# A change to a kernel

A Trainium2 kernel in Tile. Each change is traced through the code before it is run; then its result is given, and at the end why.

## The inputs

From the reference program:

~~~python
D_MODEL = 1024
BATCH = 1
SEQ = 256
DEPTH = 2
FOX_HEADS = 4
FOX_HEAD_DIM = 64
MOBA_HEADS = 4
MOBA_HEAD_DIM = 64
MOBA_BLOCK = 256
MOBA_TOPK = 3
MOBA_Q_CHUNK = 32
MLA_HEADS = 8
MLA_NOPE_DIM = 64
MLA_ROPE_DIM = 32
MLA_V_DIM = 64
MLA_Q_RANK = 256
MLA_KV_RANK = 128
ROPE_THETA = 10000.0
T5_BUCKETS = 32
T5_MAX_DISTANCE = 128
Q_BLOCK = 128
D_FF = -(-8 * D_MODEL // (3 * 256)) * 256
RMS_EPS = 1e-6
FOX_W = FOX_HEADS * FOX_HEAD_DIM
MOBA_W = MOBA_HEADS * MOBA_HEAD_DIM
MLA_W = MLA_HEADS * MLA_V_DIM
MIX_WIDTH = FOX_W + MOBA_W + MLA_W
IN_SIZES = (FOX_W, FOX_W, FOX_W, FOX_HEADS, MOBA_W, MOBA_W, MOBA_W, MLA_Q_RANK, MLA_KV_RANK, MLA_ROPE_DIM)
IN_WIDTH = 3 * FOX_W + FOX_HEADS + 3 * MOBA_W + MLA_Q_RANK + MLA_KV_RANK + MLA_ROPE_DIM
kernel_name = 'hybrid_fox_moba_mla_block'
_drawn_inputs = setup_inputs
def setup_inputs(seed: int = 0) -> dict:
    key = jax.random.key(seed)
    ks = jax.random.split(key, 20)
    f32 = jnp.float32
    def nrm(k, shape, scale):
        return jax.random.normal(k, shape, f32) * scale
    def gain(k, shape):
        return 1.0 + 0.1 * jax.random.normal(k, shape, f32)
    L = DEPTH
    return {
        'x': nrm(ks[0], (BATCH, SEQ, D_MODEL), 1.0),
        'c': nrm(ks[1], (BATCH, D_MODEL), 1.0),
        't5_table': nrm(ks[2], (T5_BUCKETS, MOBA_HEADS), 0.5),
        'w_ada': nrm(ks[3], (L, D_MODEL, 6 * D_MODEL), D_MODEL ** -0.5),
        'b_ada': nrm(ks[4], (L, 6 * D_MODEL), 0.02),
        'g_mix_pre': gain(ks[5], (L, D_MODEL)),
        'g_mix_post': gain(ks[6], (L, D_MODEL)),
        'w_in': nrm(ks[7], (L, D_MODEL, IN_WIDTH), D_MODEL ** -0.5),
        'b_forget': 2.0 + 0.5 * jax.random.normal(ks[8], (L, FOX_HEADS), f32),
        'g_q_lat': gain(ks[9], (L, MLA_Q_RANK)),
        'w_uq': nrm(ks[10], (L, MLA_Q_RANK, MLA_HEADS * (MLA_NOPE_DIM + MLA_ROPE_DIM)), MLA_Q_RANK ** -0.5),
        'g_kv_lat': gain(ks[11], (L, MLA_KV_RANK)),
        'w_ukv': nrm(ks[12], (L, MLA_KV_RANK, MLA_HEADS * (MLA_NOPE_DIM + MLA_V_DIM)), MLA_KV_RANK ** -0.5),
        'g_group': gain(ks[13], (L, MIX_WIDTH)),
        'w_out': nrm(ks[14], (L, MIX_WIDTH, D_MODEL), MIX_WIDTH ** -0.5),
        'g_ffn_pre': gain(ks[15], (L, D_MODEL)),
        'g_ffn_post': gain(ks[16], (L, D_MODEL)),
        'w_gate_up': nrm(ks[17], (L, D_MODEL, 2 * D_FF), D_MODEL ** -0.5),
        'w_down': nrm(ks[18], (L, D_FF, D_MODEL), D_FF ** -0.5),
    }
def setup_inputs(seed=0):
    import zlib
    import numpy as np
    out = dict(_drawn_inputs(seed))
    spreads = {}
    factors = {'g_q_lat': 3.483}
    for name, (base, spread) in spreads.items():
        noise = np.random.default_rng([zlib.crc32(name.encode()), seed]).standard_normal(out[name].shape)
        drawn = base * np.exp(spread * noise) if base else spread * noise
        out[name] = __import__('jax').numpy.asarray(drawn.astype(out[name].dtype))
    for name, factor in factors.items():
        out[name] = (out[name] * factor).astype(out[name].dtype)
    return out
~~~

## The kernel

This version passes the check below.

~~~python
import math
from contextlib import ExitStack
import concourse.bass as bass
import concourse.tile as tile
from concourse import mybir
from concourse._compat import with_exitstack
F32 = mybir.dt.float32
F32R = mybir.dt.float32r
AF = mybir.ActivationFunctionType
ALU = mybir.AluOpType
P = 128
L = 2
D = 1024
S = 256
KC = D // P
FF = 2816
NF = FF // P
EPS = 1e-6
NEG = -1.0e30
QSCALE = 96 ** -0.5
LOOKAHEAD = 3
LAG = 3
HEADF = 3
@with_exitstack
def block_kernel(ctx, tc, A, out):
    nc = tc.nc
    PE, DVE, ACT, POOL, SP = nc.tensor, nc.vector, nc.scalar, nc.gpsimd, nc.sync
    const = ctx.enter_context(tc.tile_pool(name="const", bufs=1))
    wpool = ctx.enter_context(tc.tile_pool(name="wpool", bufs=4))
    act = ctx.enter_context(tc.tile_pool(name="act", bufs=1))
    wk = ctx.enter_context(tc.tile_pool(name="wk", bufs=2))
    dram = ctx.enter_context(tc.tile_pool(name="dram", bufs=1, space=bass.MemoryType.DRAM))
    psum = ctx.enter_context(tc.tile_pool(name="psum", bufs=2, space=bass.MemoryType.PSUM))
    def pa(name, n=512):
        return psum.tile([P, n], F32, tag="pa", bufs=4, name=name)
    def pg(name, n=512):
        return psum.tile([P, n], F32, tag="pg", bufs=2, name=name)
    def pm(name, n=512):
        return psum.tile([P, n], F32, tag="pm", bufs=2, name=name)
    def mixer_order(l):
        va = [("a" if l == 0 else "b", l, j) for j in range(4)]
        vv = [("v1", l, 0), ("v1", l, 1), ("vm", l, 0)]
        o = va + vv if l == 0 else vv + va
        o += [("uq", l, 0), ("ukv", l, 0), ("qk", l, 0), ("qk", l, 1)]
        return o + [("out", l, j) for j in (2, 3, 0, 1)]
    def ffn_order(l):
        o = []
        for f in range(NF):
            o.append(("gu", l, f))
            if f % 2 == 1 and LAG <= f:
                o.append(("dn", l, (f - LAG) // 2))
        done = [j for k, _, j in o if k == "dn"]
        return o + [("dn", l, j) for j in range(len(done), NF // 2)]
    order = []
    for l in range(L):
        order += mixer_order(l) + ffn_order(l)
    where = {k: i for i, k in enumerate(order)}
    width = {"a": (896, 2), "v1": (876, 2), "ukv": (1024, 1)}
    ready = {}
    state = {"n": 0}
    def split(dst_h, dst_l, src):
        ACT.activation(dst_h, src, AF.Copy)
        DVE.tensor_tensor(dst_l, src, dst_h.bitcast(F32), op=ALU.subtract)
    def prep(key):
        kind, l, j = key
        step, nh = width.get(kind, (1024, 2))
        if kind == "v1" and j == 1:
            step, nh = 584, 1
        if kind == "b" and j == 1:
            nh = 1
        raw = wpool.tile([P, 2048], F32, tag="raw", bufs=3, name="raw_" + kind)
        src = A["w_" + kind]
        if kind == "v1":
            src = src[l, :, j * 1752:j * 1752 + step * nh]
        elif kind == "b":
            o = (0, 2048, 3072, 5120)[j]
            src = src[:, o:o + step * nh]
        else:
            src = src[j] if kind == "a" else src[l, j]
        SP.dma_start(raw[:, :step * nh], src)
        parts = []
        for u in range(nh):
            wh = wpool.tile([P, 1024], F32R, tag="wh", bufs=6, name="wh")
            wl = wpool.tile([P, 1024], F32R, tag="wl", bufs=6, name="wl")
            split(wh[:, :step], wl[:, :step], raw[:, u * step:(u + 1) * step])
            parts.append((wh[:, :step], wl[:, :step]))
        ready[key] = parts
    def weights(key):
        i = where[key]
        while state["n"] <= min(i + LOOKAHEAD, len(order) - 1):
            prep(order[state["n"]])
            state["n"] += 1
        return ready.pop(key)
    def mm3(ps, w, x, start, stop):
        PE.matmul(ps, w[0], x[1], start=start, stop=False)
        PE.matmul(ps, w[0], x[0], start=False, stop=False)
        PE.matmul(ps, w[1], x[0], start=False, stop=stop)
    def mm3t(ps, x, w, start, stop):
        PE.matmul(ps, x[1], w[0], start=start, stop=False)
        PE.matmul(ps, x[0], w[0], start=False, stop=False)
        PE.matmul(ps, x[0], w[1], start=False, stop=stop)
    first_set = ACT.preload_act_table_set("natural_log_exp_and_others")
    c_sb = const.tile([P, KC], F32, name="c_sb")
    SP.dma_start(c_sb, A["c"])
    x = const.tile([P, 2, D], F32, name="x")
    for t in range(2):
        ACT.dma_start(x[:, t, :], A["x"][:, t, :])
    consts = {}
    for n, w in (("ident", 128), ("tri", 128), ("mask", 256), ("qtab", 256), ("ktab", 128),
                 ("sel", 128), ("ones", 128)):
        consts[n] = const.tile([P, w], F32, name=n)
        ACT.dma_start(consts[n], A["k_" + n])
    ident, tri, mask, qtab, ktab, sel, ones = (consts[n] for n in (
        "ident", "tri", "mask", "qtab", "ktab", "sel", "ones"))
    cols = const.tile([P, L, 59], F32, name="cols")
    ACT.dma_start(cols, A["cols"])
    bfor = const.tile([P, L, 4], F32, name="bfor")
    ACT.dma_start(bfor, A["b_forget"][None, :, :].to_broadcast([P, L, 4]))
    mhalf = const.tile([P, 1], F32, name="mhalf")
    POOL.memset(mhalf, -0.5)
    zf = wk.tile([P, P], F32, tag="kt", bufs=2, name="zf")
    POOL.memset(zf, 0.0)
    zero = const.tile([P, P], F32R, name="zero")
    POOL.tensor_copy(zero, zf)
    epsc = const.tile([P, 1], F32, name="epsc")
    POOL.memset(epsc, EPS)
    ce = wk.tile([P, KC], F32, tag="ce", bufs=1, name="ce")
    ACT.activation(ce, c_sb, AF.Exp, scale=-1.0)
    DVE.tensor_scalar(ce, ce, 1.0, None, op0=ALU.add)
    cr = wk.tile([P, KC], F32, tag="cr", bufs=1, name="cr")
    DVE.reciprocal(cr, ce)
    DVE.tensor_tensor(cr, cr, c_sb, op=ALU.mult)
    crep = const.tile([P, KC, 32], F32, name="crep")
    DVE.tensor_copy(crep, cr[:, :, None].to_broadcast([P, KC, 32]))
    mobab = const.tile([P, 4, S], F32, name="mobab")
    def t5_bias():
        tab = wk.tile([32, 4], F32, tag="tab", bufs=1, name="tab")
        ACT.dma_start(tab, A["t5_table"])
        oneh = wk.tile([32, 512], F32, tag="xn", bufs=2, name="oneh")
        ACT.dma_start(oneh, A["k_onehot"])
        far = wk.tile([P, 512], F32, tag="xn", bufs=2, name="far")
        ACT.dma_start(far, A["k_far"][None, :].to_broadcast([P, 512]))
        scr = dram.tile([P, 4, 512], F32, name="scr")
        for h in range(4):
            tp = pg("tp")
            PE.matmul(tp, tab[:, h:h + 1].to_broadcast([32, P]), oneh, start=True, stop=True)
            band = wk.tile([P, 512], F32, tag="bg", bufs=2, name="band")
            DVE.tensor_tensor(band, tp, far, op=ALU.add)
            ACT.dma_start(scr[:, h, :], band)
        base = scr[:, :, :]
        toep = bass.AP(base.tensor, base.offset + 127, [[2047, P], [512, 4], [1, S]])
        ACT.dma_start(mobab, toep)
    def ada_chunk(l, j):
        raw = wpool.tile([P, KC, 256], F32, tag="ada", bufs=2, name="adaw")
        SP.dma_start(raw, A["w_ada"][l, j].rearrange("p (k c) -> p k c", k=KC))
        ps = pm("adap", 256)
        for kc in range(KC):
            g = kc % 4
            PE.matmul(ps[32 * g:32 * g + 32, :], crep[:, kc, :], raw[:, kc, :],
                      start=kc < 4, stop=kc >= 4, tile_position=(0, 32 * g))
        sb = wk.tile([P, 256], F32, tag="adasb", bufs=2, name="adasb")
        ACT.activation(sb, ps, AF.Copy)
        return sb
    def ada_scale(l, which, AB, kc):
        sb = ada_chunk(l, (0 if which == 0 else 12) + kc)
        ps = pm("adac", 256)
        for u in range(2):
            PE.transpose(ps[:, u * P:(u + 1) * P], sb[:, u * P:(u + 1) * P], ident)
        ab = AB[:, kc, :]
        DVE.tensor_reduce(ab, ps.rearrange("p (u g r) -> p u g r", u=2, g=4)[:, :, :, 0], op=ALU.add,
                          axis=mybir.AxisListType.X)
        o = which * 16 + 2 * kc
        DVE.tensor_tensor(ab, ab, cols[:, l, o:o + 2], op=ALU.add)
        gcol = 32 + which * 8 + kc
        DVE.scalar_tensor_tensor(ab[:, 1:2], ab[:, 1:2], 1.0, cols[:, l, gcol:gcol + 1],
                                 op0=ALU.add, op1=ALU.mult)
    def ada_gate(l, which, GP, j):
        sb = ada_chunk(l, (8 if which == 0 else 20) + j)
        ps = pm("adag", 256)
        PE.matmul(ps, sel, sb, start=True, stop=True)
        sl = slice(j * 256, (j + 1) * 256)
        bg = wk.tile([P, 2, 256], F32, tag="bg", bufs=2, name="bg")
        SP.dma_start(bg, A["bgate"][l, which, :, sl][None, :, :].to_broadcast([P, 2, 256]))
        DVE.tensor_tensor(GP[:, sl], ps, bg[:, 0, :], op=ALU.add)
        DVE.tensor_tensor(GP[:, sl], GP[:, sl], bg[:, 1, :], op=ALU.mult)
    ABs, GPs = {}, {}
    def gate_step(l, which, j):
        if j == 0:
            GPs[l, which] = act.tile([P, D], F32, tag="gp", bufs=1, name=f"gp{l}{which}")
        ada_gate(l, which, GPs[l, which], j)
    def scale_step(l, which, kc):
        if kc == 0:
            ABs[l, which] = act.tile([P, KC, 2], F32, tag="ab", bufs=3, name=f"ab{l}{which}")
        ada_scale(l, which, ABs[l, which], kc)
    def rstd_of(ms, extra=0.0):
        r = wk.tile([P, 1], F32, tag="rs1", bufs=4, name="rs1")
        DVE.tensor_scalar(r, ms, extra, EPS, op0=ALU.add, op1=ALU.add)
        POOL.tensor_tensor(r, r, mhalf, op=ALU.pow)
        return r
    def normed(t):
        ss = wk.tile([P, 1], F32, tag="ss", bufs=4, name="ss")
        xn = wk.tile([P, D], F32, tag="xn", bufs=2, name="xn")
        ACT.activation(xn, x[:, t, :], AF.Square, scale=1.0 / 32, accum_out=ss)
        r = rstd_of(ss)
        for n in range(2):
            sl = slice(n * 512, (n + 1) * 512)
            DVE.tensor_scalar(xn[:, sl], x[:, t, sl], r, None, op0=ALU.mult)
        return xn
    def modulate(dH, dL, src, ab):
        n = src.shape[-1]
        v = wk.tile([P, S], F32, tag="hv", bufs=2, name="hv")[:, :n]
        ACT.activation(v, src, AF.Identity, bias=ab[:, 0:1], scale=ab[:, 1:2])
        DVE.tensor_copy(dH, v)
        DVE.tensor_tensor(dL, v, dH.bitcast(F32), op=ALU.subtract)
    def pre_norm(AB, hH, hL, t):
        xn = normed(t)
        ts_ = slice(t * P, (t + 1) * P)
        for half in range(2):
            tp = pm("xT")
            for q in range(4):
                kc = half * 4 + q
                PE.transpose(tp[:, q * P:(q + 1) * P], xn[:, kc * P:(kc + 1) * P], ident)
            for q in range(4):
                kc = half * 4 + q
                modulate(hH[:, kc, ts_], hL[:, kc, ts_], tp[:, q * P:(q + 1) * P], AB[:, kc, :])
    def new_h(name):
        hH = act.tile([P, KC, S], F32R, tag="hH", bufs=1, name=name + "H")
        hL = act.tile([P, KC, S], F32R, tag="hL", bufs=1, name=name + "L")
        return hH, hL
    def post_norm(y, GP, t):
        s2 = wk.tile([P, 2], F32, tag="s2", bufs=4, name="s2")
        yg = wk.tile([P, D], F32, tag="xn", bufs=2, name="yg")
        junk = wk.tile([P, D], F32, tag="xn", bufs=2, name="junk2")
        for n in range(2):
            sl = slice(n * 512, (n + 1) * 512)
            ACT.activation(junk[:, sl], y[n], AF.Square, scale=1.0 / 32, accum_out=s2[:, n:n + 1])
            DVE.tensor_tensor(yg[:, sl], y[n], GP[:, sl], op=ALU.mult)
        r = rstd_of(s2[:, 0:1], s2[:, 1:2])
        for n in range(2):
            sl = slice(n * 512, (n + 1) * 512)
            DVE.scalar_tensor_tensor(x[:, t, sl], yg[:, sl], r, x[:, t, sl], op0=ALU.mult, op1=ALU.add)
    def rstd_bc(sq, n, name, after=None):
        ps = pm("st", S)
        PE.matmul(ps, ones, sq, start=True, stop=True)
        t = wk.tile([P, S], F32, tag="lnv", bufs=2, name=name)
        i = ACT.activation(t, ps, AF.Ln, bias=epsc, scale=1.0 / n)
        ACT.activation(t, t, AF.Exp, scale=-0.5)
        if after is not None:
            order_after(i, after)
        return t
    def order_after(inst, first):
        tc.add_manual_dep(inst.ins, first.ins.name,
                          mybir.DependencyInfo(mybir.DependencyClass.NoSync, mybir.DependencyReason.DATA),
                          reason="activation tables")
    def softmax(s, b0, b1):
        e = wk.tile([P, 384], F32, tag="e", bufs=3, name="e")
        mx = wk.tile([P, 2], F32, tag="mx", bufs=4, name="mx")
        DVE.tensor_tensor_reduce(out=e[:, 0:P], in0=s[:, 0:P], in1=b0, op0=ALU.add, op1=ALU.max,
                                 scale=1.0, scalar=-3.0e38, accum_out=mx[:, 0:1])
        DVE.tensor_tensor_reduce(out=e[:, P:3 * P], in0=s[:, P:3 * P], in1=b1, op0=ALU.add, op1=ALU.max,
                                 scale=1.0, scalar=-3.0e38, accum_out=mx[:, 1:2])
        nm = wk.tile([P, 2], F32, tag="nm", bufs=4, name="nm")
        DVE.tensor_scalar(nm, mx, -1.0, None, op0=ALU.mult)
        sm = wk.tile([P, 2], F32, tag="sm", bufs=4, name="sm")
        ACT.activation(e[:, 0:P], e[:, 0:P], AF.Exp, bias=nm[:, 0:1], accum_out=sm[:, 0:1])
        ACT.activation(e[:, P:3 * P], e[:, P:3 * P], AF.Exp, bias=nm[:, 1:2], accum_out=sm[:, 1:2])
        ri = wk.tile([P, 2], F32, tag="ri", bufs=4, name="ri")
        DVE.reciprocal(ri, sm)
        DVE.tensor_scalar(e[:, 0:P], e[:, 0:P], ri[:, 0:1], None, op0=ALU.mult)
        DVE.tensor_scalar(e[:, P:3 * P], e[:, P:3 * P], ri[:, 1:2], None, op0=ALU.mult)
        return e
    def pv(e, o, lo, v0, v1):
        pt = pg("pt")
        for i in range(3):
            PE.transpose(pt[:, i * P:(i + 1) * P], e[:, i * P:(i + 1) * P], ident)
        pts = wk.tile([P, 384], F32, tag="pts", bufs=2, name="pts")
        ACT.activation(pts, pt[:, :384], AF.Copy)
        tp = (0, lo)
        PE.matmul(o[lo:lo + 64, 0:P], v0, pts[:, 0:P], start=True, stop=True, tile_position=tp)
        PE.matmul(o[lo:lo + 64, P:S], v0, pts[:, P:S], start=True, stop=False, tile_position=tp)
        PE.matmul(o[lo:lo + 64, P:S], v1, pts[:, S:384], start=False, stop=True, tile_position=tp)
    def scores(s, q, k, tp):
        kw = {} if tp is None else {"tile_position": tp}
        PE.matmul(s[:, 0:P], q[:, 0:P], k[:, 0:P], start=True, stop=True, **kw)
        PE.matmul(s[:, P:3 * P], q[:, P:S], k, start=True, stop=True, **kw)
    def group(l, kc0, n, pairs, oH, oL, name, fill):
        oT = wk.tile([P, len(pairs), S], F32, tag=f"oT{len(pairs)}", bufs=1, name=name)
        acc = wk.tile([P, S], F32, tag="sq", bufs=3, name="acc")
        for j, f in enumerate(pairs):
            o = pm("o", S)
            f(o)
            DVE.tensor_copy(oT[:, j, :], o)
            sq = acc if j == 0 else wk.tile([P, S], F32, tag="sq", bufs=3, name="osq")
            ACT.activation(sq, o, AF.Square)
            if j:
                DVE.tensor_tensor(acc, acc, sq, op=ALU.add)
            fill()
        r = rstd_bc(acc, n, name + "r")
        for j in range(len(pairs)):
            gc = cols[:, l, 51 + kc0 + j:52 + kc0 + j]
            v = wk.tile([P, S], F32, tag="ov", bufs=2, name="ov")
            DVE.scalar_tensor_tensor(v, oT[:, j, :], gc, r, op0=ALU.mult, op1=ALU.mult)
            split(oH[:, kc0 + j, :], oL[:, kc0 + j, :], v)
    def fproj(ps, w, h):
        wh, wl = (t.rearrange("p (k c) -> p k c", k=KC) for t in w)
        for kc in range(KC):
            mm3(ps, (wh[:, kc, :], wl[:, kc, :]), (h[0][:, kc, :], h[1][:, kc, :]), kc == 0, kc == KC - 1)
    def values(l):
        w1 = []
        for j, ns in ((0, (3, 3)), (1, (2,))):
            for part, n in zip(weights(("v1", l, j)), ns):
                for q in range(n):
                    w1.append(tuple(t[:, q * 292:(q + 1) * 292] for t in part))
        w2 = []
        for part in weights(("vm", l, 0)):
            for q in range(4):
                w2.append(tuple(t[:, q * 256:(q + 1) * 256] for t in part))
        return w1, w2
    def value_proj(w, h, t):
        n = w[0][0].shape[-1]
        ps = pa("vps")
        ts_ = slice(t * P, (t + 1) * P)
        for kc in range(KC):
            mm3t(ps[:, :n], (h[0][:, kc, ts_], h[1][:, kc, ts_]), w[kc], kc == 0, kc == KC - 1)
        return ps
    def mixer(l, h, prepare, fill, after):
        cq, ckv, qf, kf = None, None, None, None
        vf = act.tile([P, 2, 256], F32, tag="vf", name="vf")
        vm = act.tile([P, 2, 256], F32, tag="vm", name="vm")
        z = act.tile([P, 2, 4], F32, tag="z", name="z")
        kt = [None, None]
        def after_v1(ps, t):
            ACT.activation(vf[:, t, :], ps[:, 0:256], AF.Copy)
            DVE.tensor_tensor(z[:, t, :], ps[:, 256:260], bfor[:, l, :], op=ALU.add)
            ka = wk.tile([P, 2, 32], F32, tag="ka", bufs=2, name="ka")
            DVE.tensor_tensor(ka[:, 0, :], ps[:, 260:292], ktab[:, t * 64:t * 64 + 32], op=ALU.mult)
            DVE.tensor_tensor(ka[:, 1, 0:16], ps[:, 276:292], ktab[:, t * 64 + 32:t * 64 + 48], op=ALU.mult)
            DVE.tensor_tensor(ka[:, 1, 16:32], ps[:, 260:276], ktab[:, t * 64 + 48:t * 64 + 64], op=ALU.mult)
            kt[t] = wk.tile([P, 4, 32], F32, tag="kt", bufs=2, name="kt")
            DVE.tensor_tensor(kt[t], ka[:, 0:1, :].to_broadcast([P, 4, 32]),
                              ka[:, 1:2, :].to_broadcast([P, 4, 32]), op=ALU.add)
        def after_vm(ps, t):
            ACT.activation(vm[:, t, :], ps[:, 0:256], AF.Copy)
        def phase_v(ts):
            w1, w2 = vw
            for t in ts:
                after_v1(value_proj(w1, h, t), t)
                after_vm(value_proj(w2, h, t), t)
        def phase_a():
            ps = [pa(n) for n in ("cq", "ckv", "qf", "kf")]
            slots = [(ps[0], 0), (ps[0], 1), (ps[1], 0), (ps[2], 0), (ps[2], 1), (ps[3], 0), (ps[3], 1)]
            for kc in range(KC):
                prepare(kc)
                if kc % 2 == 0:
                    w = weights(("a", l, kc // 2))
                wh, wl = w[kc % 2]
                if kc == 0:
                    for i in (0, 2, 3):
                        PE.matmul(ps[i], zero, wh[:, 0:512], start=True, stop=False)
                for i, (b, u) in enumerate(slots):
                    c = slice(i * P, (i + 1) * P)
                    mm3(b[:, u * S:(u + 1) * S], (wh[:, c], wl[:, c]), (h[0][:, kc, :], h[1][:, kc, :]),
                        kc == 0 and b is ps[1], kc == KC - 1 and b is ps[1])
                if kc == KC - 1:
                    for i in (0, 2, 3):
                        PE.matmul(ps[i], zero, wh[:, 0:512], start=False, stop=True)
            return ps
        def phase_f():
            ps = [pa(n) for n in ("cq", "ckv", "qf", "kf")]
            for j, n in enumerate((2, 1, 2, 2)):
                w = weights(("b", l, j))
                for u in range(n):
                    fproj(ps[j][:, u * S:(u + 1) * S], w[u], h)
            return ps
        if l == 0:
            cq, ckv, qf, kf = phase_a()
        else:
            vw = values(l)
            for t in range(2):
                prepare(t)
                phase_v([t])
            cq, ckv, qf, kf = phase_f()
        acc = wk.tile([P, S], F32, tag="sq", bufs=3, name="acq")
        sq = wk.tile([P, S], F32, tag="sq", bufs=3, name="scq")
        ACT.activation(acc, cq[:, 0:S], AF.Square)
        ACT.activation(sq, cq[:, S:2 * S], AF.Square)
        DVE.tensor_tensor(acc, acc, sq, op=ALU.add)
        sqk = wk.tile([P, S], F32, tag="sq", bufs=3, name="sqk")
        ACT.activation(sqk, ckv[:, 0:S], AF.Square)
        rk = rstd_bc(sqk, 128, "rk", after)
        kvH = act.tile([P, S], F32R, tag="kvH", name="kvH")
        kvL = act.tile([P, S], F32R, tag="kvL", name="kvL")
        v = wk.tile([P, S], F32, tag="ov", bufs=2, name="ckvn")
        DVE.scalar_tensor_tensor(v, ckv[:, 0:S], cols[:, l, 50:51], rk, op0=ALU.mult, op1=ALU.mult)
        split(kvH, kvL, v)
        cqH = act.tile([P, 2, S], F32R, tag="cqH", name="cqH")
        cqL = act.tile([P, 2, S], F32R, tag="cqL", name="cqL")
        for u in range(2):
            v = wk.tile([P, S], F32, tag="ov", bufs=2, name="cqv")
            DVE.tensor_scalar(v, cq[:, u * S:(u + 1) * S], cols[:, l, 48 + u:49 + u], None, op0=ALU.mult)
            split(cqH[:, u, :], cqL[:, u, :], v)
        rq = rstd_bc(acc, 256, "rq", after)
        qt = act.tile([P, S], F32, tag="qt", name="qt")
        DVE.tensor_tensor(qt, qtab, rq, op=ALU.mult)
        def qk_out(ps, i, j):
            t = act.tile([P, 2, S], F32, tag=f"qk{i}{j}", name=f"qk{i}{j}")
            ACT.activation(t, ps.rearrange("p (u s) -> p u s", u=2), AF.Copy, scale=0.125 if j == 0 else 1.0)
            return t
        qkf = [qk_out(qf, 0, 0), qk_out(kf, 0, 1)]
        if l == 0:
            vw = values(l)
            phase_v(range(2))
        kx = act.tile([P, 8, S], F32, tag="kx", name="kx")
        kp = pm("kp", S)
        for t in range(2):
            PE.transpose(kp[:, t * P:(t + 1) * P], kt[t].rearrange("p a b -> p (a b)"), ident)
        for b in range(2):
            ACT.activation(kx[64:P, 2 * b:2 * b + 2, :], kp[64:P, None, :].to_broadcast([64, 2, S]), AF.Copy)
        za = wk.tile([P, 2, 4], F32, tag="za", bufs=1, name="za")
        i0 = ACT.activation(za, z, AF.Abs)
        i1 = ACT.activation(za, za, AF.Exp, scale=-1.0)
        if after is not None:
            order_after(i1, after)
        ACT.activation(za, za, AF.Ln, bias=1.0)
        DVE.tensor_scalar(z, z, -1.0, 0.0, op0=ALU.mult, op1=ALU.max)
        nl = act.tile([P, 2, 4], F32, tag="nl", name="nl")
        DVE.tensor_tensor(nl, z, za, op=ALU.add)
        gq = pm("gq", 8)
        PE.matmul(gq[:, 0:4], tri, nl[:, 0, :], start=True, stop=True)
        PE.matmul(gq[:, 4:8], ones, nl[:, 0, :], start=True, stop=False)
        PE.matmul(gq[:, 4:8], tri, nl[:, 1, :], start=False, stop=True)
        gqs = act.tile([P, 8], F32, tag="gqs", name="gqs")
        DVE.tensor_copy(gqs, gq)
        foxb = act.tile([P, 4, 384], F32, tag="foxb", name="foxb")
        for hd in range(4):
            gk = pm("gk", S)
            n0 = nl[:, 0, hd:hd + 1].to_broadcast([P, P])
            n1 = nl[:, 1, hd:hd + 1].to_broadcast([P, P])
            PE.matmul(gk[:, 0:P], n0, tri, start=True, stop=True)
            PE.matmul(gk[:, P:S], n0, ones, start=True, stop=False)
            PE.matmul(gk[:, P:S], n1, tri, start=False, stop=True)
            DVE.scalar_tensor_tensor(foxb[:, hd, 0:P], gk[:, 0:P], gqs[:, hd:hd + 1], mask[:, P:S],
                                     op0=ALU.subtract, op1=ALU.add)
            DVE.scalar_tensor_tensor(foxb[:, hd, P:384], gk, gqs[:, 4 + hd:5 + hd], mask,
                                     op0=ALU.subtract, op1=ALU.add)
        wuq = weights(("uq", l, 0))
        wukv = weights(("ukv", l, 0))[0]
        vc = act.tile([P, 2, 512], F32, tag="vc", name="vc")
        for t in range(2):
            ps = pa("vcp")
            ts_ = slice(t * P, (t + 1) * P)
            mm3t(ps, (kvH[:, ts_], kvL[:, ts_]), (wukv[0][:, 512:1024], wukv[1][:, 512:1024]), True, True)
            ACT.activation(vc[:, t, :], ps, AF.Copy)
        def mla_pair(hp):
            def f(o):
                ps = pa("kn", S)
                b = 2 * (hp % 2)
                c = slice(hp * P, (hp + 1) * P)
                mm3(ps, (wukv[0][:, c], wukv[1][:, c]), (kvH, kvL), True, True)
                for u in range(2):
                    ACT.activation(kx[0:64, b + u, :], ps[u * 64:(u + 1) * 64, :], AF.Copy)
                qp = pa("qp")
                qx = wk.tile([P, 2, S], F32, tag="qx", bufs=2, name="qx")
                for u in range(2):
                    c = slice((2 * hp + u) * P, (2 * hp + u + 1) * P)
                    for kc in range(2):
                        mm3(qp[:, u * S:(u + 1) * S], (wuq[kc][0][:, c], wuq[kc][1][:, c]),
                            (cqH[:, kc, :], cqL[:, kc, :]), kc == 0, kc == 1)
                DVE.tensor_tensor(qx, qp.rearrange("p (u s) -> p u s", u=2),
                                  qt[:, None, :].to_broadcast([P, 2, S]), op=ALU.mult)
                es = []
                for u in range(2):
                    s = pa("s")
                    scores(s, qx[:, u, :], kx[:, b + u, :], None)
                    es.append(softmax(s, mask[:, P:S], mask))
                for u in range(2):
                    hd = 2 * hp + u
                    pv(es[u], o, 64 * u, vc[:, 0, hd * 64:(hd + 1) * 64], vc[:, 1, hd * 64:(hd + 1) * 64])
            return f
        oH, oL = new_h(f"o{l}")
        group(l, 4, 512, [mla_pair(hp) for hp in range(4)], oH, oL, "oc", fill)
        def head_pair(qk, v, b0, b1, hp):
            def f(o):
                ss = [pa("s") for u in range(2)]
                for u in range(2):
                    r = slice(64 * u, 64 * u + 64)
                    scores(ss[u], qk[0][r, hp, :], qk[1][r, hp, :], (64 * u, 0))
                es = [softmax(ss[u], b0(2 * hp + u), b1(2 * hp + u)) for u in range(2)]
                for u in range(2):
                    hd = 2 * hp + u
                    pv(es[u], o, 64 * u, v[:, 0, hd * 64:(hd + 1) * 64], v[:, 1, hd * 64:(hd + 1) * 64])
            return f
        qkm = []
        for j in range(2):
            w = weights(("qk", l, j))
            ps = pa("qkp")
            for u in range(2):
                fproj(ps[:, u * S:(u + 1) * S], w[u], h)
            qkm.append(qk_out(ps, 1, j))
        def fox():
            group(l, 0, 256, [head_pair(qkf, vf, lambda d: foxb[:, d, 0:P], lambda d: foxb[:, d, P:384], hp)
                              for hp in range(2)], oH, oL, "of", fill)
        def moba():
            group(l, 2, 256, [head_pair(qkm, vm, lambda d: mobab[:, d, P:S], lambda d: mobab[:, d, :], hp)
                              for hp in range(2)], oH, oL, "om", fill)
        fox()
        ws = {}
        ys = [[None, None], [None, None]]
        def out_step(t, kc):
            if kc // 2 not in ws:
                ws[kc // 2] = weights(("out", l, kc // 2))
            if ys[t][0] is None:
                ys[t] = [pa("y") for n in range(2)]
            wu = ws[kc // 2][kc % 2]
            ts_ = slice(t * P, (t + 1) * P)
            for n in range(2):
                ns = slice(n * 512, (n + 1) * 512)
                mm3t(ys[t][n], (oH[:, kc, ts_], oL[:, kc, ts_]), (wu[0][:, ns], wu[1][:, ns]),
                     kc == 4, kc == 3)
        moba()
        for kc in (4, 5, 6, 7, 0, 1):
            out_step(0, kc)
        for kc in (4, 5):
            out_step(1, kc)
        for kc in (2, 3):
            out_step(0, kc)
        for kc in (6, 7, 0, 1, 2, 3):
            out_step(1, kc)
        return ys
    def ffn(l, hH, hL, norm, fill):
        hid = act.tile([P, 4, 2, S], F32R, tag="kx", name="hid")
        ys = [[None, None], [None, None]]
        guw = {}
        def up_tokens(f, t):
            if f not in guw:
                guw[f] = weights(("gu", l, f))
            ts_ = slice(t * P, (t + 1) * P)
            ps = pg("gut")
            for kc in range(KC):
                c = slice(kc % 4 * 256, (kc % 4 + 1) * 256)
                wh, wl = guw[f][kc // 4]
                mm3t(ps[:, :256], (hH[:, kc, ts_], hL[:, kc, ts_]), (wh[:, c], wl[:, c]), kc == 0, kc == KC - 1)
            sg = wk.tile([P, S], F32, tag="hv", bufs=2, name="sgt")
            ACT.activation(sg[:, :P], ps[:, 0:P], AF.Silu)
            hv = wk.tile([P, S], F32, tag="ov", bufs=2, name="fft")
            DVE.tensor_tensor(hv[:, :P], sg[:, :P], ps[:, P:2 * P], op=ALU.mult)
            tp = pm("hT", P)
            PE.transpose(tp, hv[:, :P], ident)
            fH, fL = hid[:, f % 4, 0, ts_], hid[:, f % 4, 1, ts_]
            split(fH, fL, tp)
        def up(f):
            w = weights(("gu", l, f))
            ps = pg("gu")
            for u in range(2):
                fproj(ps[:, u * S:(u + 1) * S], w[u], (hH, hL))
            sg = wk.tile([P, S], F32, tag="hv", bufs=2, name="sg")
            last["silu"] = ACT.activation(sg, ps[:, 0:S], AF.Silu)
            hv = wk.tile([P, S], F32, tag="ov", bufs=2, name="ffv")
            DVE.tensor_tensor(hv, sg, ps[:, S:2 * S], op=ALU.mult)
            split(hid[:, f % 4, 0, :], hid[:, f % 4, 1, :], hv)
        def down(f, w, t):
            if ys[t][0] is None:
                ys[t] = [pa("y") for n in range(2)]
            ts_ = slice(t * P, (t + 1) * P)
            for n in range(2):
                ns = slice(n * 512, (n + 1) * 512)
                mm3t(ys[t][n], (hid[:, f % 4, 0, ts_], hid[:, f % 4, 1, ts_]), (w[0][:, ns], w[1][:, ns]),
                     f == 0, f == NF - 1)
        for t in range(2):
            norm(t)
            for f in range(HEADF):
                up_tokens(f, t)
        nd = 0
        for f in range(NF):
            if f >= HEADF:
                up(f)
                fill(f)
            if f % 2 == 1 and f >= LAG:
                w = weights(("dn", l, nd))
                for g in (2 * nd, 2 * nd + 1):
                    for t in range(2):
                        down(g, w[g % 2], t)
                nd += 1
        rest = {j: weights(("dn", l, j)) for j in range(nd, NF // 2)}
        for t in range(2):
            for j in range(nd, NF // 2):
                for g in (2 * j, 2 * j + 1):
                    down(g, rest[j][g % 2], t)
        return ys
    todo = []
    last = {}
    def fill(n=1):
        for _ in range(n):
            if todo:
                f, *a = todo.pop(0)
                f(*a)
    after = None
    for l in range(L):
        h = new_h(f"h{l}a")
        if l == 0:
            xn = [normed(t) for t in range(2)]
            def prepare(kc, h=h, xn=xn):
                scale_step(0, 0, kc)
                tp = pg("xT0", S)
                for t in range(2):
                    PE.transpose(tp[:, t * P:(t + 1) * P], xn[t][:, kc * P:(kc + 1) * P], ident)
                modulate(h[0][:, kc, :], h[1][:, kc, :], tp, ABs[0, 0][:, kc, :])
                if kc == 7:
                    t5_bias()
        else:
            def prepare(t, h=h, l=l):
                pre_norm(ABs[l, 0], h[0], h[1], t)
        todo += [(gate_step, l, 0, j) for j in range(4)] + [(scale_step, l, 1, j) for j in range(KC)]
        ys = mixer(l, h, prepare, fill, after)
        fill(len(todo))
        h = new_h(f"h{l}f")
        def norm(t, l=l, h=h, ys=ys):
            post_norm(ys[t], GPs[l, 0], t)
            pre_norm(ABs[l, 1], h[0], h[1], t)
        todo += [(gate_step, l, 1, j) for j in range(4)]
        if l + 1 < L:
            todo += [(scale_step, l + 1, 0, j) for j in range(KC)]
        ys = ffn(l, *h, norm, lambda f: fill(1) if f >= 4 else None)
        fill(len(todo))
        if l + 1 < L:
            after = ACT.preload_act_table_set("natural_log_exp_and_others")
            order_after(after, last["silu"])
        for t in range(2):
            post_norm(ys[t], GPs[l, 1], t)
            if l == L - 1:
                SP.dma_start(out[t], x[:, t, :])
def _bucket(n):
    import numpy as np
    n = np.maximum(n, 0)
    nf = np.maximum(n, 16).astype(np.float32)
    large = 16 + (np.log(nf / np.float32(16)) / np.float32(math.log(8.0)) * np.float32(16)).astype(np.int32)
    return np.where(n < 16, n, np.minimum(large, 31))
def _constants():
    import numpy as np
    f = np.float32
    p = np.arange(P)
    j = np.arange(S)
    out = {}
    out["k_ident"] = np.eye(P, dtype=f)
    out["k_tri"] = (p[:, None] <= p[None, :]).astype(f)
    out["k_ones"] = np.ones((P, P), f)
    out["k_mask"] = np.where(j[None, :] <= P + p[:, None], 0.0, NEG).astype(f)
    sel = np.zeros((P, P), f)
    sel[::32] = 1.0
    out["k_sel"] = sel
    half = 16
    inv = (1.0 / (f(10000.0) ** (np.arange(half, dtype=f) / f(half)))).astype(f)
    ang = np.arange(S, dtype=f)[None, :] * inv[:, None]
    cos, sin = np.cos(ang).astype(f), np.sin(ang).astype(f)
    cos2 = np.concatenate([cos, cos])
    sin2 = np.concatenate([-sin, sin])
    out["k_qtab"] = (np.concatenate([np.ones((64, S), f), cos2, sin2]) * QSCALE).astype(f)
    out["k_ktab"] = np.concatenate([cos2, sin2]).T.reshape(2, P, 64).transpose(1, 0, 2).reshape(P, P)
    dist = 255 - np.arange(512)
    oneh = np.zeros((32, 512), f)
    b = _bucket(dist)
    for m in range(512):
        if dist[m] >= 0:
            oneh[b[m], m] = 1.0
    out["k_onehot"] = oneh
    out["k_far"] = np.where(dist >= 0, 0.0, NEG).astype(f)
    return {k: np.ascontiguousarray(v) for k, v in out.items()}
def _layout(inputs):
    import numpy as np
    g = {k: np.asarray(v) for k, v in inputs.items()}
    o = {}
    o["x"] = g["x"][0].reshape(2, P, D).transpose(1, 0, 2)
    o["c"] = g["c"][0].reshape(KC, P).T
    o["t5_table"] = g["t5_table"]
    o["b_forget"] = g["b_forget"]
    def kchunks(w):
        l, k, n = w.shape
        return w.reshape(l, k // P, P, n).transpose(0, 2, 1, 3)
    ada = kchunks(g["w_ada"])
    parts = [ada[..., i * D:(i + 1) * D] for i in range(6)]
    ch = []
    for s, c, gt in ((0, 1, 2), (3, 4, 5)):
        for kc in range(KC):
            k = slice(kc * P, (kc + 1) * P)
            ch.append(np.concatenate([parts[s][..., k], parts[c][..., k]], axis=-1))
        for j in range(4):
            ch.append(parts[gt][..., j * 256:(j + 1) * 256])
    o["w_ada"] = np.stack(ch, axis=1).reshape(L, 24, P, 2048)
    w = kchunks(g["w_in"])
    sizes = [256, 256, 256, 4, 256, 256, 256, 256, 128, 32]
    offs = np.cumsum([0] + sizes)
    names = ["qf", "kf", "vf", "f", "qm", "km", "vm", "cq", "ckv", "kr"]
    cols = {n: w[..., offs[i]:offs[i + 1]] for i, n in enumerate(names)}
    def units(t):
        l, p, k, n = t.shape
        return t.reshape(l, p, k, n // P, P).transpose(0, 1, 3, 2, 4).reshape(l, p, -1)
    a = np.concatenate([cols[n] for n in ("cq", "ckv", "qf", "kf")], axis=-1)
    o["w_a"] = a[0].reshape(P, 4, 1792).transpose(1, 0, 2)
    o["w_b"] = units(a)[1]
    o["w_v1"] = np.concatenate([cols["vf"], cols["f"], cols["kr"]], axis=-1).reshape(L, P, -1)
    o["w_vm"] = cols["vm"].reshape(L, 1, P, -1)
    o["w_qk"] = np.stack([units(cols[n]) for n in ("qm", "km")], axis=1)
    uq = kchunks(g["w_uq"]).reshape(L, P, 2, 8, 96)
    rot = uq[..., 64:]
    uq = np.concatenate([uq, rot[..., 16:], rot[..., :16]], axis=-1)
    o["w_uq"] = uq.reshape(L, 1, P, 2048)
    ukv = g["w_ukv"].reshape(L, P, 8, 2, 64).transpose(0, 1, 3, 2, 4)
    o["w_ukv"] = ukv.reshape(L, 1, P, 1024)
    o["w_out"] = kchunks(g["w_out"]).reshape(L, P, 4, 2048).transpose(0, 2, 1, 3)
    gu = kchunks(g["w_gate_up"]).reshape(L, P, KC, 2, NF, P)
    o["w_gu"] = np.concatenate([gu[:, :, :, :, :HEADF].transpose(0, 4, 1, 2, 3, 5).reshape(L, -1, P, 2048),
                                gu[:, :, :, :, HEADF:].transpose(0, 4, 1, 3, 2, 5).reshape(L, -1, P, 2048)], axis=1)
    o["w_dn"] = kchunks(g["w_down"]).reshape(L, P, NF // 2, 2048).transpose(0, 2, 1, 3)
    def col(v):
        return v.reshape(L, -1, P).transpose(2, 0, 1)
    b = g["b_ada"].reshape(L, 6, D)
    def pair(u, v):
        return np.stack([col(u), col(v)], axis=-1).reshape(P, L, -1)
    o["cols"] = np.concatenate([pair(b[:, 0], b[:, 1]), pair(b[:, 3], b[:, 4]),
                                col(g["g_mix_pre"]), col(g["g_ffn_pre"]), col(g["g_q_lat"]),
                                col(g["g_kv_lat"]), col(g["g_group"])], axis=2)
    o["bgate"] = np.stack([np.stack([b[:, 2], g["g_mix_post"]], axis=1),
                           np.stack([b[:, 5], g["g_ffn_post"]], axis=1)], axis=1)
    return o
def kernel(**inputs):
    import numpy as _np
    import concourse.bacc as _bacc
    from concourse.bass_utils import run_bass_kernel_spmd as _run
    data = _layout(inputs)
    data.update(_constants())
    nc = _bacc.Bacc("TRN2", target_bir_lowering=False, num_devices=1)
    arrays, args = {}, {}
    for name, a in data.items():
        a = _np.ascontiguousarray(a)
        arrays[f"in_{name}_dram"] = a
        args[name] = nc.dram_tensor(f"in_{name}_dram", a.shape, mybir.dt.from_np(a.dtype), kind="ExternalInput").ap()
    out = nc.dram_tensor("out_0_dram", (2, P, D), F32, kind="ExternalOutput").ap()
    with tile.TileContext(nc) as tc:
        block_kernel(tc, args, out)
    r = _run(nc, [arrays], core_ids=[0])
    return r.results[0]["out_0_dram"].reshape(1, S, D)
~~~

## The check

Each version is built for the chip and then run in the instruction-level simulator with its race detector on. The run must end, and the outputs must be finite and agree with the reference within bounds. A version can fail by a data race, a semaphore race, a deadlock, NaN or inf, wrong values, a read of memory that it has not written, or a refusal by the build. The simulator fills memory that was never written with NaN and refuses most reads of bytes that still belong to an earlier tile. Tile gives a tile its slot at its first write; tiles of one tag take their slots in the order in which the code first writes them, while other ready work may be reordered; a deadlock over slots is found when the kernel is built.

## Change 1, to the kernel above

~~~diff
--- before.py
+++ after.py
@@ -38,7 +38,7 @@
     def pm(name, n=512):
         return psum.tile([P, n], F32, tag="pm", bufs=2, name=name)
     def mixer_order(l):
-        va = [("a" if l == 0 else "b", l, j) for j in range(4)]
+        va = [("a", l, j) for j in range(KC)] if l == 0 else [("b", l, j) for j in range(4)]
         vv = [("v1", l, 0), ("v1", l, 1), ("vm", l, 0)]
         o = va + vv if l == 0 else vv + va
         o += [("uq", l, 0), ("ukv", l, 0), ("qk", l, 0), ("qk", l, 1)]
@@ -55,7 +55,7 @@
     for l in range(L):
         order += mixer_order(l) + ffn_order(l)
     where = {k: i for i, k in enumerate(order)}
-    width = {"a": (896, 2), "v1": (876, 2), "ukv": (1024, 1)}
+    width = {"a": (896, 1), "v1": (876, 2), "ukv": (1024, 1)}
     ready = {}
     state = {"n": 0}
     def split(dst_h, dst_l, src):
@@ -87,7 +87,8 @@
         ready[key] = parts
     def weights(key):
         i = where[key]
-        while state["n"] <= min(i + LOOKAHEAD, len(order) - 1):
+        ahead = 0 if key[0] == "a" else LOOKAHEAD
+        while state["n"] <= min(i + ahead, len(order) - 1):
             prep(order[state["n"]])
             state["n"] += 1
         return ready.pop(key)
@@ -100,22 +101,18 @@
         PE.matmul(ps, x[0], w[0], start=False, stop=False)
         PE.matmul(ps, x[0], w[1], start=False, stop=stop)
     first_set = ACT.preload_act_table_set("natural_log_exp_and_others")
-    c_sb = const.tile([P, KC], F32, name="c_sb")
-    SP.dma_start(c_sb, A["c"])
+    first = const.tile([P, 254], F32, name="first")
+    SP.dma_start(first, A["first"])
+    c_sb = first[:, 0:8]
+    cols = first[:, 8:126].rearrange("p (l n) -> p l n", l=L)
+    ident = first[:, 126:254]
     x = const.tile([P, 2, D], F32, name="x")
     for t in range(2):
-        ACT.dma_start(x[:, t, :], A["x"][:, t, :])
-    consts = {}
-    for n, w in (("ident", 128), ("tri", 128), ("mask", 256), ("qtab", 256), ("ktab", 128),
-                 ("sel", 128), ("ones", 128)):
-        consts[n] = const.tile([P, w], F32, name=n)
-        ACT.dma_start(consts[n], A["k_" + n])
-    ident, tri, mask, qtab, ktab, sel, ones = (consts[n] for n in (
-        "ident", "tri", "mask", "qtab", "ktab", "sel", "ones"))
-    cols = const.tile([P, L, 59], F32, name="cols")
-    ACT.dma_start(cols, A["cols"])
+        SP.dma_start(x[:, t, :], A["x"][:, t, :])
+    shp = const.tile([P, 1024], F32, name="shp")
+    tri, sel, ones, ktab = (shp[:, i * P:(i + 1) * P] for i in range(4))
+    mask, qtab = (shp[:, 512 + i * S:512 + (i + 1) * S] for i in range(2))
     bfor = const.tile([P, L, 4], F32, name="bfor")
-    ACT.dma_start(bfor, A["b_forget"][None, :, :].to_broadcast([P, L, 4]))
     mhalf = const.tile([P, 1], F32, name="mhalf")
     POOL.memset(mhalf, -0.5)
     zf = wk.tile([P, P], F32, tag="kt", bufs=2, name="zf")
@@ -135,24 +132,30 @@
     mobab = const.tile([P, 4, S], F32, name="mobab")
     def t5_bias():
         tab = wk.tile([32, 4], F32, tag="tab", bufs=1, name="tab")
-        ACT.dma_start(tab, A["t5_table"])
+        SP.dma_start(tab, A["t5_table"])
         oneh = wk.tile([32, 512], F32, tag="xn", bufs=2, name="oneh")
-        ACT.dma_start(oneh, A["k_onehot"])
+        SP.dma_start(oneh, A["k_onehot"])
         far = wk.tile([P, 512], F32, tag="xn", bufs=2, name="far")
-        ACT.dma_start(far, A["k_far"][None, :].to_broadcast([P, 512]))
+        SP.dma_start(far, A["k_far"][None, :].to_broadcast([P, 512]))
         scr = dram.tile([P, 4, 512], F32, name="scr")
         for h in range(4):
             tp = pg("tp")
             PE.matmul(tp, tab[:, h:h + 1].to_broadcast([32, P]), oneh, start=True, stop=True)
             band = wk.tile([P, 512], F32, tag="bg", bufs=2, name="band")
             DVE.tensor_tensor(band, tp, far, op=ALU.add)
-            ACT.dma_start(scr[:, h, :], band)
+            SP.dma_start(scr[:, h, :], band)
         base = scr[:, :, :]
         toep = bass.AP(base.tensor, base.offset + 127, [[2047, P], [512, 4], [1, S]])
-        ACT.dma_start(mobab, toep)
-    def ada_chunk(l, j):
+        SP.dma_start(mobab, toep)
+    def ada_chunk(l, j, vector):
         raw = wpool.tile([P, KC, 256], F32, tag="ada", bufs=2, name="adaw")
         SP.dma_start(raw, A["w_ada"][l, j].rearrange("p (k c) -> p k c", k=KC))
+        if vector:
+            sb = wk.tile([P, 256], F32, tag="adasb", bufs=2, name="adasb")
+            DVE.tensor_scalar(sb, raw[:, 0, :], crep[:, 0, 0:1], None, op0=ALU.mult)
+            for kc in range(1, KC):
+                DVE.scalar_tensor_tensor(sb, raw[:, kc, :], crep[:, kc, 0:1], sb, op0=ALU.mult, op1=ALU.add)
+            return sb
         ps = pm("adap", 256)
         for kc in range(KC):
             g = kc % 4
@@ -161,37 +164,42 @@
         sb = wk.tile([P, 256], F32, tag="adasb", bufs=2, name="adasb")
         ACT.activation(sb, ps, AF.Copy)
         return sb
-    def ada_scale(l, which, AB, kc):
-        sb = ada_chunk(l, (0 if which == 0 else 12) + kc)
+    def ada_scale(l, which, AB, kc, vector):
+        sb = ada_chunk(l, (0 if which == 0 else 12) + kc, vector)
         ps = pm("adac", 256)
-        for u in range(2):
-            PE.transpose(ps[:, u * P:(u + 1) * P], sb[:, u * P:(u + 1) * P], ident)
         ab = AB[:, kc, :]
-        DVE.tensor_reduce(ab, ps.rearrange("p (u g r) -> p u g r", u=2, g=4)[:, :, :, 0], op=ALU.add,
-                          axis=mybir.AxisListType.X)
         o = which * 16 + 2 * kc
-        DVE.tensor_tensor(ab, ab, cols[:, l, o:o + 2], op=ALU.add)
+        if vector:
+            for u in range(2):
+                PE.matmul(ps[:, u:u + 1], sb[:, u * P:(u + 1) * P], ones[:, 0:1], start=True, stop=True)
+            DVE.tensor_tensor(ab, ps[:, 0:2], cols[:, l, o:o + 2], op=ALU.add)
+        else:
+            for u in range(2):
+                PE.transpose(ps[:, u * P:(u + 1) * P], sb[:, u * P:(u + 1) * P], ident)
+            DVE.tensor_reduce(ab, ps.rearrange("p (u g r) -> p u g r", u=2, g=4)[:, :, :, 0], op=ALU.add,
+                              axis=mybir.AxisListType.X)
+            DVE.tensor_tensor(ab, ab, cols[:, l, o:o + 2], op=ALU.add)
         gcol = 32 + which * 8 + kc
         DVE.scalar_tensor_tensor(ab[:, 1:2], ab[:, 1:2], 1.0, cols[:, l, gcol:gcol + 1],
                                  op0=ALU.add, op1=ALU.mult)
-    def ada_gate(l, which, GP, j):
-        sb = ada_chunk(l, (8 if which == 0 else 20) + j)
+    def ada_gate(l, which, GP, j, vector):
+        sb = ada_chunk(l, (8 if which == 0 else 20) + j, vector)
         ps = pm("adag", 256)
-        PE.matmul(ps, sel, sb, start=True, stop=True)
+        PE.matmul(ps, ones if vector else sel, sb, start=True, stop=True)
         sl = slice(j * 256, (j + 1) * 256)
         bg = wk.tile([P, 2, 256], F32, tag="bg", bufs=2, name="bg")
         SP.dma_start(bg, A["bgate"][l, which, :, sl][None, :, :].to_broadcast([P, 2, 256]))
         DVE.tensor_tensor(GP[:, sl], ps, bg[:, 0, :], op=ALU.add)
         DVE.tensor_tensor(GP[:, sl], GP[:, sl], bg[:, 1, :], op=ALU.mult)
     ABs, GPs = {}, {}
-    def gate_step(l, which, j):
+    def gate_step(l, which, j, vector=False):
         if j == 0:
             GPs[l, which] = act.tile([P, D], F32, tag="gp", bufs=1, name=f"gp{l}{which}")
-        ada_gate(l, which, GPs[l, which], j)
-    def scale_step(l, which, kc):
+        ada_gate(l, which, GPs[l, which], j, vector)
+    def scale_step(l, which, kc, vector=False):
         if kc == 0:
             ABs[l, which] = act.tile([P, KC, 2], F32, tag="ab", bufs=3, name=f"ab{l}{which}")
-        ada_scale(l, which, ABs[l, which], kc)
+        ada_scale(l, which, ABs[l, which], kc, vector)
     def rstd_of(ms, extra=0.0):
         r = wk.tile([P, 1], F32, tag="rs1", bufs=4, name="rs1")
         DVE.tensor_scalar(r, ms, extra, EPS, op0=ALU.add, op1=ALU.add)
@@ -351,9 +359,7 @@
             slots = [(ps[0], 0), (ps[0], 1), (ps[1], 0), (ps[2], 0), (ps[2], 1), (ps[3], 0), (ps[3], 1)]
             for kc in range(KC):
                 prepare(kc)
-                if kc % 2 == 0:
-                    w = weights(("a", l, kc // 2))
-                wh, wl = w[kc % 2]
+                wh, wl = weights(("a", l, kc))[0]
                 if kc == 0:
                     for i in (0, 2, 3):
                         PE.matmul(ps[i], zero, wh[:, 0:512], start=True, stop=False)
@@ -410,6 +416,7 @@
         if l == 0:
             vw = values(l)
             phase_v(range(2))
+            t5_bias()
         kx = act.tile([P, 8, S], F32, tag="kx", name="kx")
         kp = pm("kp", S)
         for t in range(2):
@@ -443,6 +450,7 @@
                                      op0=ALU.subtract, op1=ALU.add)
             DVE.scalar_tensor_tensor(foxb[:, hd, P:384], gk, gqs[:, 4 + hd:5 + hd], mask,
                                      op0=ALU.subtract, op1=ALU.add)
+        fill(2)
         wuq = weights(("uq", l, 0))
         wukv = weights(("ukv", l, 0))[0]
         vc = act.tile([P, 2, 512], F32, tag="vc", name="vc")
@@ -478,7 +486,7 @@
                     pv(es[u], o, 64 * u, vc[:, 0, hd * 64:(hd + 1) * 64], vc[:, 1, hd * 64:(hd + 1) * 64])
             return f
         oH, oL = new_h(f"o{l}")
-        group(l, 4, 512, [mla_pair(hp) for hp in range(4)], oH, oL, "oc", fill)
+        group(l, 4, 512, [mla_pair(hp) for hp in range(4)], oH, oL, "oc", lambda: fill(2))
         def head_pair(qk, v, b0, b1, hp):
             def f(o):
                 ss = [pa("s") for u in range(2)]
@@ -605,8 +613,9 @@
                 for t in range(2):
                     PE.transpose(tp[:, t * P:(t + 1) * P], xn[t][:, kc * P:(kc + 1) * P], ident)
                 modulate(h[0][:, kc, :], h[1][:, kc, :], tp, ABs[0, 0][:, kc, :])
-                if kc == 7:
-                    t5_bias()
+                if kc == 3:
+                    SP.dma_start(shp, A["shapes"])
+                    SP.dma_start(bfor, A["b_forget"][None, :, :].to_broadcast([P, L, 4]))
         else:
             def prepare(t, h=h, l=l):
                 pre_norm(ABs[l, 0], h[0], h[1], t)
@@ -617,9 +626,9 @@
         def norm(t, l=l, h=h, ys=ys):
             post_norm(ys[t], GPs[l, 0], t)
             pre_norm(ABs[l, 1], h[0], h[1], t)
-        todo += [(gate_step, l, 1, j) for j in range(4)]
+        todo += [(gate_step, l, 1, j, True) for j in range(4)]
         if l + 1 < L:
-            todo += [(scale_step, l + 1, 0, j) for j in range(KC)]
+            todo += [(scale_step, l + 1, 0, j, True) for j in range(KC)]
         ys = ffn(l, *h, norm, lambda f: fill(1) if f >= 4 else None)
         fill(len(todo))
         if l + 1 < L:
@@ -641,7 +650,6 @@
     p = np.arange(P)
     j = np.arange(S)
     out = {}
-    out["k_ident"] = np.eye(P, dtype=f)
     out["k_tri"] = (p[:, None] <= p[None, :]).astype(f)
     out["k_ones"] = np.ones((P, P), f)
     out["k_mask"] = np.where(j[None, :] <= P + p[:, None], 0.0, NEG).astype(f)
@@ -664,13 +672,14 @@
             oneh[b[m], m] = 1.0
     out["k_onehot"] = oneh
     out["k_far"] = np.where(dist >= 0, 0.0, NEG).astype(f)
-    return {k: np.ascontiguousarray(v) for k, v in out.items()}
+    shapes = np.concatenate([out.pop(k) for k in ("k_tri", "k_sel", "k_ones", "k_ktab", "k_mask", "k_qtab")], axis=1)
+    out["shapes"] = shapes
+    return out
 def _layout(inputs):
     import numpy as np
     g = {k: np.asarray(v) for k, v in inputs.items()}
     o = {}
     o["x"] = g["x"][0].reshape(2, P, D).transpose(1, 0, 2)
-    o["c"] = g["c"][0].reshape(KC, P).T
     o["t5_table"] = g["t5_table"]
     o["b_forget"] = g["b_forget"]
     def kchunks(w):
@@ -695,7 +704,7 @@
         l, p, k, n = t.shape
         return t.reshape(l, p, k, n // P, P).transpose(0, 1, 3, 2, 4).reshape(l, p, -1)
     a = np.concatenate([cols[n] for n in ("cq", "ckv", "qf", "kf")], axis=-1)
-    o["w_a"] = a[0].reshape(P, 4, 1792).transpose(1, 0, 2)
+    o["w_a"] = a[0].transpose(1, 0, 2)
     o["w_b"] = units(a)[1]
     o["w_v1"] = np.concatenate([cols["vf"], cols["f"], cols["kr"]], axis=-1).reshape(L, P, -1)
     o["w_vm"] = cols["vm"].reshape(L, 1, P, -1)
@@ -716,9 +725,11 @@
     b = g["b_ada"].reshape(L, 6, D)
     def pair(u, v):
         return np.stack([col(u), col(v)], axis=-1).reshape(P, L, -1)
-    o["cols"] = np.concatenate([pair(b[:, 0], b[:, 1]), pair(b[:, 3], b[:, 4]),
+    cols = np.concatenate([pair(b[:, 0], b[:, 1]), pair(b[:, 3], b[:, 4]),
                                 col(g["g_mix_pre"]), col(g["g_ffn_pre"]), col(g["g_q_lat"]),
                                 col(g["g_kv_lat"]), col(g["g_group"])], axis=2)
+    o["first"] = np.concatenate([g["c"][0].reshape(KC, P).T, cols.reshape(P, -1), np.eye(P, dtype=np.float32)],
+                                axis=1)
     o["bgate"] = np.stack([np.stack([b[:, 2], g["g_mix_post"]], axis=1),
                            np.stack([b[:, 5], g["g_ffn_post"]], axis=1)], axis=1)
     return o
~~~

### Trace

1. Hunks in order.
- `mixer_order`, `width`, `weights`: layer 0's "a" weights become 8 keys of one 896-column part each, with `ahead = 0`. Tags raw, wh, wl.
- Constants: the `first` tile (254 columns) holds c, cols and ident. The `shp` tile (1024 columns) holds tri, sel, ones, ktab, mask, qtab. The `bfor` DMA is taken away from this place, and x moves to SP.
- `t5_bias`: its DMAs move to SP, and the call moves to after `phase_v` in layer 0.
- `ada_chunk`, `ada_scale`, `ada_gate`: new `vector` path on DVE. Tags ada, adasb, pm, bg.
- `gate_step`, `scale_step`: extra argument, True for the steps queued for the FFN.
- `phase_a`: `weights(("a", l, kc))[0]` on each trip.
- `mixer`: `fill(2)` after foxb, and `lambda: fill(2)` in the MLA group.
- `prepare`: at `kc == 3` it loads `shp` and `bfor`.
- Host: `shapes`, `first`, and `w_a` as `a[0].transpose(1, 0, 2)`.

2. Weight shapes. `a[0]` is (128, 8, 896), because 256+128+256+256 = 896, and transposed it is (8, 128, 896). `src[j]` is [128, 896]. `step * nh` = 896, so `raw[:, :896]` matches and one part is split. Trip kc = 0 uses `wh[:, 0:512]` for the zero matmul and slots 0..6 reach column 896. Trips 4 and 7 take keys 4 and 7. The old layout held kc pairs as 2 × 896, so the values are the same. Key 7 is fetched at the last trip, and the closing zero matmul reads its `wh`, which is finite.

3. Does `ahead = 0` break the slot order? Trip k preps exactly key k, since `state["n"]` is k. Then `weights(("v1", 0, 0))` at index 8 preps 8..11: v1_0 (2 parts), v1_1 (1), vm (2), uq (2), which is 7 allocations over 6 wh slots. The second uq part is allocation 15 and needs allocation 9 (v1_0's first part) released. That release follows `value_proj` for both t, later in the code. Its operands v1_0, v1_1 and vm are allocations 9..13 and need only slots of a2..a6 (allocations 3..7), whose readers come earlier in the code.

4. The vps outputs then need pa slots. These come from cq, ckv, qf and kf, whose readers all precede `values(l)` in the code. The drains of vps (ACT Copy, DVE add and products) read vps, bfor and ktab, none of which depends on uq. So no cycle exists, only ready work passing the waiting split. From index 8 on, every later prep falls at the same call as formerly, because layer 0's keys after "a" all shift by 4.

5. Who writes shp before its reads? Up to trip 3, `scale_step(0, 0, kc)` with `vector=False` reads crep, `cols` and `ident`. Both views lie in `first`, which is loaded at the top. `ones` is first read in `rstd_bc`, qtab after that, ktab in `after_v1`, mask and tri at foxb, sel in `ada_gate`. All follow `SP.dma_start(shp, A["shapes"])` at kc = 3 of `phase_a`. bfor's first reader is `after_v1`, also later. Slices of shp taken before its first write are symbolic, as is `wk.tile(...)[:, :n]` in `modulate`.

6. Host order. The list is k_tri, k_sel, k_ones, k_ktab, k_mask, k_qtab: 4 × 128 + 2 × 256 = 1024. The unpack is `tri, sel, ones, ktab`, then `mask, qtab`, in agreement. `first`: 8 + 118 + 128 = 254, where cols has 16+16+8+8+2+1+8 = 59 per layer and is flattened layer-major, as `"p (l n) -> p l n"` undoes. The rebinding of `cols` on the host follows the dictionary's last use. All arrays are float32, and `kernel` makes them contiguous. No `A["c"]`, `A["cols"]` or `A["k_ident"]` read remains.

7. Space. Old const columns: 1152 + 118 + 8 = 1278. New: 254 + 1024 = 1278. No tag elsewhere grows.

8. Moved `t5_bias`. oneh and far take tag xn (2 slots); the two `normed` tiles there were last read by the kc = 7 transposes. tp takes pg, last held by xT0, whose `modulate` readers are earlier. Band takes bg, which the gate steps use only later. mobab is read by `moba()`, after. Does the toep read meet unfinished scr writes, now that SP issues both? The Trainium skill's DMA page says DMAs on one queue are not ordered and a dependent DMA must wait on the semaphore. scr is a pool tile, and toep is built on its `base.tensor`; Tile tracks the accesses and makes that wait. The top index is 127 + 127·2047 + 1536 + 255 = 261887, below 262144.

9. Vector chunk. `sb[p, c]` becomes the sum over kc of raw[p, kc, c] times crep[p, kc, 0]. The in-place `scalar_tensor_tensor` has `sb` as in1 and out at equal addresses, so each element is read before its own write. The previous DVE write is a tracked dependency. The scalar is [P, 1] at partition 0, as are both SBUF tensors, so no quadrant mismatch arises.

10. Vector scale. `PE.matmul(ps[:, u:u + 1], sb[:, u * P:(u + 1) * P], ones[:, 0:1])` gives out[m, 0] = sum over p of sb[p, u·128+m], shape [128, 1]. The second `start=True` falls in the same bank. By the PSUM page of the Trainium skill it clears bits, not data, and column 0 is already complete. DVE then reads `ps[:, 0:2]` as its only PSUM input, and only written columns. Scale and shift land in ab[:, 0] and ab[:, 1], as the reduce did.

11. Vector gate. ones.T @ sb puts the full column sum on every row, so `GP` gets the value that sel gave from four group rows. sel is still used where `vector` is False. A mismatch of path would double or drop terms, but both `ada_chunk` and the matmul take the same flag.

12. Fill counts. Mixer: 12 steps; `fill(2)` after foxb, then 4 × 2 in MLA, then fox takes the last 2. Is gp's single slot free at layer 1's early `fill(2)`? gp01's readers are the two `post_norm` calls before `mixer(1)`. gp(l, 1) is written from f = 4, after both `norm(t)`. The ab tag has 3 slots, and at (1, 1) only (0, 0) need be gone. In MLA, `o` in pm is read by the copy and Square before `fill()`, so adap/adac rotate through 2 slots with no held tile.

13. ACT tables. The FFN steps now put no ACT copy on the engine. `order_after(after, last["silu"])` still names a Silu that nothing later feeds. No cycle arises.

14. Weighing. The riskiest new accesses are the late shp load, closed by the `kc == 3` DMA preceding every reader of its views, and the one-column matmuls, closed by their complete [128, 1] outputs. Shapes, slots and sums agree, and no fault was found. The forecast is a pass.

Verdict before the run: it passes the check (chance of passing: 90 in 100).

### Result

The version passed the check.

## Why change 1 passed

A near version deadlocked:

~~~text
DeadlockException: Deadlock detected!
Tile oneh_368 (needed by I-369, InstDMACopy from kernel.py::139) is waiting for a slot of tag 'xn' of pool 'wk' (bufs=2); all of that tag's slots are held by xn_100, xn_108.
Tile vps_674 (needed by I-675, InstMatmult from kernel.py::100) is waiting for a slot of tag 'pa' of pool 'psum' (bufs=4); all of that tag's slots are held by ckv_119, cq_118, kf_121, qf_120.
Tile wh_640 (needed by I-642, InstActivation from kernel.py::62) is waiting for a slot of tag 'wh' (without tag= or offset=, a tile's tag is its name) of pool 'wpool' (bufs=6); all of that tag's slots are held by wh_449, wh_502, wh_555, wh_624, wh_628, wh_634.
[cut]
~~~

From that version to this one:

~~~diff
--- before.py
+++ after.py
@@ -132,6 +132,4 @@
     mobab = const.tile([P, 4, S], F32, name="mobab")
     def t5_bias():
-        SP.dma_start(shp, A["shapes"])
-        SP.dma_start(bfor, A["b_forget"][None, :, :].to_broadcast([P, L, 4]))
         tab = wk.tile([32, 4], F32, tag="tab", bufs=1, name="tab")
         SP.dma_start(tab, A["t5_table"])
@@ -419,4 +417,5 @@
             vw = values(l)
             phase_v(range(2))
+            t5_bias()
         kx = act.tile([P, 8, S], F32, tag="kx", name="kx")
         kp = pm("kp", S)
@@ -615,6 +614,7 @@
                     PE.transpose(tp[:, t * P:(t + 1) * P], xn[t][:, kc * P:(kc + 1) * P], ident)
                 modulate(h[0][:, kc, :], h[1][:, kc, :], tp, ABs[0, 0][:, kc, :])
-                if kc == 4:
-                    t5_bias()
+                if kc == 3:
+                    SP.dma_start(shp, A["shapes"])
+                    SP.dma_start(bfor, A["b_forget"][None, :, :].to_broadcast([P, L, 4]))
         else:
             def prepare(t, h=h, l=l):
~~~

The tightest place is tag `xn`, which has two slots. For layer 0, `xn = [normed(t) for t in range(2)]` fills both. `PE.transpose(tp[:, t * P:(t + 1) * P], xn[t][:, kc * P:(kc + 1) * P], ident)` reads both on every trip up to kc = 7. `oneh` and `far` need the same two slots.

The near version called `t5_bias()` under `if kc == 4`, with trips 5 to 7 still to read. Its message says that `oneh_368` waits for `xn`, held by `xn_100` and `xn_108`.

The printed lines give a likely closing edge. `tp = pg("tp")` is first written before trip 5's `pg("xT0", S)` and reads `oneh`. By the given rule on tag order, the transposes that would free `xn` stand behind it. The `vps_674` wait for cq, ckv, qf and kf, and the `wh_640` wait, are likely consequences, since `phase_a` cannot end. The message is cut and does not print the whole cycle.

Here `t5_bias()` follows `phase_v(range(2))`, after the last transposes. The original kernel was protected by `if kc == 7`, below that trip's transposes. The `shp` and `bfor` loads need no shared slot. At `kc == 3` they still precede all their readers. The deciding rule, slots in order of first write, comes from the stated Tile behaviour; the message gives only the waits and the holders.

On a chip. No chip run of this version is shown, and a pass in the simulator leaves that open.

The trace in hindsight. Step 8 decided it: "the two `normed` tiles there were last read by the kc = 7 transposes". It also cleared `pg`.

Step 4 is false: "From index 8 on, every later prep falls at the same call as formerly". Keys v1_0, v1_1 and vm (now 8 to 10, formerly 4 to 6) were prepared at the calls for a1, a2 and a3. Now all three are prepared at the v1_0 call. Only from uq on do the calls agree.

Step 5 is false in "mask and tri at foxb": tri is first read at `PE.matmul(gq[:, 0:4], tri, nl[:, 0, :]`, still after the load.

Step 10 has the order reversed in "Scale and shift land in ab[:, 0] and ab[:, 1]": the shift lands in `ab[:, 0]` and the scale in `ab[:, 1]`, as `bias=ab[:, 0:1], scale=ab[:, 1:2]` in `modulate` reads them. The columns are the same as in the original kernel, so the result is not affected.

Step 8's wait between the `scr` writes and `toep` rested on Tile's unseen tracking. The pass settles that doubt for the simulator, and the slot doubts of steps 3, 4 and 12.

To carry over. When a call that allocates from a shared tag is moved into or out of a loop, list the tag's live holders and their last reads. Then check whether those reads need a tile of another tag that the moved call writes first.
